# A change to a kernel

A Trainium2 kernel in raw Bass. Each change is traced through the code before it is run; then its result is given, and at the end why.

## The inputs

From the reference program:

~~~python
D_MODEL = 1024
BATCH = 1
SEQ = 512
DEPTH = 1
N_Q_HEADS = 8
N_KV_HEADS = 2
HEAD_DIM = 64
Q_GROUP = N_Q_HEADS // N_KV_HEADS
ATTN_WIDTH = N_Q_HEADS * HEAD_DIM
KV_WIDTH = N_KV_HEADS * HEAD_DIM
WINDOW = 128
BLOCK = 128
N_BUCKETS = 32
MAX_DISTANCE = 128
NEG_INF = -1e30
SSM_WIDTH = D_MODEL // 2
SSM_GROUP = 16
SSM_GROUPS = SSM_WIDTH // SSM_GROUP
SSM_STATE = 64
DT_MIN = 1e-3
DT_MAX = 1e-1
N_BRANCHES = 2
D_FF = 4 * D_MODEL
IN_WIDTH = ATTN_WIDTH + 2 * KV_WIDTH + SSM_WIDTH + N_BRANCHES * D_MODEL
SPLITS = (ATTN_WIDTH, ATTN_WIDTH + KV_WIDTH, ATTN_WIDTH + 2 * KV_WIDTH,
          ATTN_WIDTH + 2 * KV_WIDTH + SSM_WIDTH, ATTN_WIDTH + 2 * KV_WIDTH + SSM_WIDTH + D_MODEL)
RMS_EPS = 1e-6
LRU_WIDTH = D_MODEL
LRU_HEADS = 16
LRU_BLOCK = LRU_WIDTH // LRU_HEADS
CONV_WIDTH = 4
CONV_LEFT = 2
RGLRU_C = 8.0
N_DIR = 2
N_HEADS = 16
N_KV_HEADS_2 = 4
GROUP = N_HEADS // N_KV_HEADS_2
D_FF_2 = ((8 * D_MODEL // 3 + 255) // 256) * 256
N_BRANCH = 2
EPS = 1e-6
def setup_inputs(seed=0):
    out = dict(first_inputs(seed))
    for name, value in second_inputs(seed + 1).items():
        if name != "x":
            out[name + "_2"] = value
    return out
def setup_inputs(seed=0):
    import zlib
    import numpy as np
    out = dict(_drawn_inputs(seed))
    spreads = {}
    factors = {'sinks': 8.0,
     'lam_re': 8.0,
     'b_gate_2': 8.0,
     'conv_b_2': 3.65,
     'lru_ba_2': 8.0,
     'lru_bx_2': 8.0,
     'attn_sink_2': 8.0,
     'norm_ffn_g_2': 2.791}
    for name, (base, spread) in spreads.items():
        noise = np.random.default_rng([zlib.crc32(name.encode()), seed]).standard_normal(out[name].shape)
        drawn = base * np.exp(spread * noise) if base else spread * noise
        out[name] = __import__('jax').numpy.asarray(drawn.astype(out[name].dtype))
    for name, factor in factors.items():
        out[name] = (out[name] * factor).astype(out[name].dtype)
    return out
~~~

## The kernel

This version passes the check below. Parts that the changes do not touch are left out, as marked.

~~~python
import itertools
from contextlib import ExitStack
import numpy as np
import concourse.bass as bass
from concourse import mybir
F32 = mybir.dt.float32
F32R = mybir.dt.float32r
ALU = mybir.AluOpType
ACT = mybir.ActivationFunctionType
AX = mybir.AxisListType
P = 128
D = 1024
T = 512
DC = D // P
# ... lines 15 to 17 left out
SSM_CH = 512
CT = SSM_CH // P
PAIRS = 16
STEP = 4
NB = T // STEP
E0 = 16
E1 = NB // E0
FF1_PARTS = 4
FF1_PART = 8
FF2_CHUNKS = [8, 8, 6]
TILES = 8
RAW = 2
RAW_LATE = 4
RING = 4
AHEAD = 2
# ... lines 33 to 48 left out
SLAB, _n = {}, 0
for _name, _c in _counts:
    SLAB[_name] = _n
# ... lines 52 to 55 left out
for _k in range(12):
    ORDER[SLAB["q"] + _k] = SLAB["q"] + (8 + _k if _k < 4 else _k - 4)
for _k in range(8):
# ... lines 59 to 65 left out
OUT, _n = {}, 0
for _name, _c in _outs:
    OUT[_name] = _n
    _n += _c
MIX_SLAB = {key: SLAB["mix"] + i for i, key in enumerate(STAGE)}
MIX_GATES = [key for key in STAGE if key[0] != "lru"]
# ... lines 72 to 78 left out
for _name, _c in _cols:
# ... lines 80 to 84 left out
MAGIC = 1.5 * 2.0 ** 23
TWO_PI = 2.0 * np.pi
# ... lines 87 to 90 left out
def build(nc, slabs, params, s5p, s5bt, s5b, s5c, bias1, nd2, x_in, out):
    ctx = ExitStack()
    with ctx:
        def sb(name, shape, dt=F32):
            return ctx.enter_context(nc.sbuf_tensor(name, shape, dt))
        def sem(name):
            return ctx.enter_context(nc.semaphore(name))
        raw_fixed = sb("raw", [P, RAW, TILES * P])
        w_hi = sb("w_hi", [P, RING, TILES * P], F32R)
        w_lo = sb("w_lo", [P, RING, TILES * P], F32R)
# ... lines 101 to 105 left out
        R = sb("R", [P, T])
        AR = 25600
        arena = sb("arena", [P, AR])
        def region(at, *shape):
            n = int(np.prod(shape))
            assert at + n <= AR, (at, shape)
            v = arena[:, at:at + n]
            if len(shape) == 2:
                v = v.rearrange("p (a b) -> p a b", a=shape[0])
            if len(shape) == 3:
                v = v.rearrange("p (a b c) -> p a b c", a=shape[0], b=shape[1])
            if len(shape) == 4:
                v = v.rearrange("p (a b c d) -> p a b c d", a=shape[0], b=shape[1], c=shape[2])
            return v
        def col(name, i=0, n=1):
            return par[:, COL[name] + i:COL[name] + i + n]
        ident = col("ident", 0, P)
        ones = col("ones", 0, P)
        X = region(0, DC, T)
        turns, cos_t = region(0, 4 * CT, E1, E0), region(0, CT, 4, NB)
        g_b, turned = region(2048, 2, 4, NB), region(3072, 2, 4, NB)
        st_b = region(24512, 2, 4, NB)
        sin_t = [region(20224 + T * ct, 4, NB) for ct in range(CT)]
        decay_t = [R.rearrange("p (a b) -> p a b", a=4), region(4096, 4, NB)]
        turns_whole = region(20224, 4 * CT, E1, E0)
        win = region(4096, CT, STEP, 2, P)
        ca = region(8192, 2, STEP + 1, PAIRS * 32).rearrange("p t k (q c) -> p t k q c", q=PAIRS)
        b_in = region(13312, 2, PAIRS, 32)
        wst = [b_in, region(2048, 2, PAIRS, 32), region(3072, 2, PAIRS, 32), region(24512, 2, PAIRS, 32)]
# ... lines 135 to 141 stand in the diff
        rho = region(24320, PAIRS)
        rot = region(24336, 4, PAIRS)
        block_ident = region(24448, 32)
        s_w = [region(16896 + PAIRS * i, PAIRS) for i in range(9)]
        f_re, f_sign = region(17040, PAIRS), region(17056, 2, PAIRS)
        a_re, a_sign = region(17088, PAIRS), region(17104, 3, PAIRS)
        Q = region(22272, 4, T)
# ... lines 149 to 186 left out
        mp = ctx.enter_context(nc.psum_tensor("mp", [P, 6, T], F32))
# ... lines 188 to 195 left out
        w_lo_ready = sem("w_lo_ready")
        half_done = sem("half_slab_done")
        out_read = sem("output_read")
# ... lines 199 to 202 left out
        h_val, h_hi_ready, h_lo_ready = sem("h_value"), sem("h_hi_ready"), sem("h_lo_ready")
# ... lines 204 to 219 left out
        z_val, h_norm = sem("z_value"), sem("normalised_value")
# ... lines 221 to 243 left out
        X_AT = {"post1": 0, "post2": 8, "ff2": 16}
# ... lines 245 to 251 left out
        def tokens(i):
            return slice(HALF * i, HALF * i + HALF)
        def tail_bank(i, m):
            return (mp if i else gp)[:, m % 2, tokens(i)]
        def tail_norm(i):
            return mp[:, 5 - i, :]
        START = 4
        TOGETHER = 6
        START_BANKS = 6
        PLACE, FREED, _last = {}, {}, {}
        for _name, _c in _outs:
            for _k in range(_c):
                _o = OUT[_name] + _k
                if _name == "u":
# ... lines 266 to 271 stand in the diff
                    PLACE[_o] = (gp, _k % 2) if _k in (4, 5) else (mp, _k % 6)
                elif _name in ("gate_s", "u2", "g2"):
                    PLACE[_o] = gp, 0
                elif _name in ("u", "k", "v", "q", "gate_a"):
                    PLACE[_o] = gp, (_o + 1) % 2
                elif _name == "mix":
                    PLACE[_o] = gp, (_k + 1) % 2
                else:
                    PLACE[_o] = gp, _o % 2
                _key = (PLACE[_o][0] is gp, PLACE[_o][1])
                FREED[_o] = _last.get(_key, -1) + 1
                _last[_key] = _o
        def bank(name, k):
            tensor, i = PLACE[OUT[name] + k]
            return tensor[:, i, :]
        def freed_by(name, k):
            return FREED[OUT[name] + k]
        SSM_WIN, SSM_IN, SSM_OUT, SSM_LOCAL = 6, [10, 13, 15, 16], [14, 15, 16], 12
        SSM_TABLE, SSM_DECAY = {9: (0, 1), 10: (2, 3)}, [9, 11, 14, 15]
        Y_BANK = [5, 5, 5, 0]
# ... lines 292 to 328 left out
            def run(self, ins):
                self.up(ins)
                self.settle()
# ... lines 332 to 334 left out
        def _(sp):
            for k in (2, 0, 1):
                sp.dma_start(s_w[k], s5p[:, k, 0:PAIRS]).then_inc(s_lam, 16)
# ... lines 338 to 340 left out
            def load_x(q):
                sp.dma_start(X[:, 2 * q:2 * q + 2, :], x_in[:, 2 * q:2 * q + 2, :]).then_inc(s_x[q], 16)
# ... lines 343 to 349 left out
            for n in range(RAW, NSLAB):
                if RAW_LAST[n] >= 0:
                    sp.wait_ge(w_lo_ready, RAW_LAST[n] + 1)
# ... lines 353 to 361 left out
        def _(pool):
            pool.wait_ge(v_done, CT)
            pool.dma_start(bias8, bias1).then_inc(s_bias, 16)
            pool.wait_ge(at_done, len(att1.units))
            pool.dma_start(X, x_in).then_inc(s_x2, 16)
# ... lines 367 to 369 left out
        def _(act):
            S = Tally(act, act_step)
            def split(n):
                if n >= NSLAB:
                    return
                act.wait_ge(s_raw[RAW_BUF[n]], 16 * RAW_USE[n])
                if n >= RING:
                    act.wait_ge(half_done, 2 * (n - RING + 1))
                nc.scalar.activation(w_hi[:, n % RING, :], raw(n), ACT.Copy).then_inc(w_hi_ready, 1)
            def square(kind, c, src):
                dst = sq[c % 2]
                if kind in FOLDED:
                    dst = Fo[:, c, :]
                elif c == 0:
                    dst = ssum
                elif c >= 3:
                    act.wait_ge(sq_added, ADDS * BY_VEC[kind] + c - 2)
                nc.scalar.activation(dst, src, ACT.Square).then_inc(sq_done, 1)
# ... lines 388 to 393 left out
            def normalised(kind, gain, wait, chunks=range(DC)):
                for c in chunks:
                    wait(c)
                    nc.scalar.activation(a_hi[:, c, :], X[:, c, :], ACT.Copy, scale=col(gain, c)).then_inc(a_hi_ready, 1)
# ... lines 398 to 402 left out
            for c in range(DC):
                act.wait_ge(s_x[c // 2], 16)
                nc.scalar.activation(h_hi[:, c, :], X[:, c, :], ACT.Copy, scale=col("g_mix_pre", c)).then_inc(h_hi_ready, 1)
# ... lines 406 to 408 left out
            for c in range(4):
                square("n1", c, X[:, c, :])
            split(2)
            for c in range(4, DC):
                square("n1", c, X[:, c, :])
            split(3)
            root("n1")
            split(4)
            act.wait_ge(disc_vec, 1)
            nc.scalar.activation(s_w[6], s_w[3], ACT.Exp).then_inc(disc_act, 1)
            for c in range(DC):
                act.wait_ge(h_norm, c + 1)
# ... lines 421 to 426 stand in the diff
                act.wait_ge(half_done, 2 * (SLAB[name] + m + 1))
                nc.scalar.activation(dst, bank(name, m) if src is None else src, func, scale=scale).then_inc(out_read, 1)
            def evacuate(name, m):
                if name == "gate_a":
                    take(name, m, gate1[m], func=ACT.Tanh, scale=0.5)
                elif name == "q":
                    take(name, m, Q[:, m, :])
                else:
                    take(name, m, KV[:, "kv".index(name), :])
            def keep_win(k):
                for part in range(2):
                    act.wait_ge(win_turned, 2 * k + part + 1)
                    nc.scalar.activation(win[:, :, STEP - 1 - k, part, :],
                                         mp[:, 2 + part, :].rearrange("p (a b) -> p a b", a=CT), ACT.Copy).then_inc(win_ready, 1)
# ... lines 441 to 443 left out
            def tables(ct):
# ... lines 445 to 449 left out
                nc.scalar.activation(c, c, ACT.Identity, scale=-2.0, bias=col("ones")).then_inc(tab_ready, 1)
            def decays(ct):
# ... lines 452 to 459 left out
                nc.scalar.activation(decay_t[ct % 2][:, :, 0:1], ones[:, 0:4].unsqueeze(2), ACT.Copy, scale=0.0).then_inc(decays_ready, 1)
            def keep_kloc():
                act.wait_ge(kloc_done, 1)
                nc.scalar.activation(kloc.rearrange("p a b c -> p (a b c)"), mp[:, 4, :], ACT.Copy).then_inc(kloc_kept, 1)
            def z_chunk(ct):
                act.wait_ge(y_done, ct + 1)
                nc.scalar.activation(U[:, ct, :].rearrange("p (b s) -> p s b", s=STEP),
                                     mp[:, Y_BANK[ct], :].rearrange("p (s b) -> p s b", s=STEP), ACT.Gelu_apprx_tanh).then_inc(z_val, 1)
                act.wait_ge(z_val, ct + 1)
                nc.scalar.activation(h_hi[:, 4 + ct, :], U[:, ct, :], ACT.Copy).then_inc(h_hi_ready, 1)
            sign_c()
            act.wait_ge(out_read, OUT["k"])
# ... lines 472 to 478 stand in the diff
                        act.wait_ge(st_ready, min(n - SLAB["gate_a"] - 3, CT - 1))
# ... lines 480 to 485 stand in the diff
                        decays(SSM_DECAY.index(n))
                    if n == SSM_LOCAL:
                        keep_kloc()
                    if n in SSM_OUT:
                        z_chunk(SSM_OUT.index(n))
                    n += 1
            def attention(A, slab0, gate, values_late=False):
                def keep_values():
                    for pp in range(A.pairs):
                        act.wait_ge(vt_done, pp + 1 + (A.u0 > 0))
                        nc.scalar.activation(A.vt[:, pp, :, :].rearrange("p a b -> p (a b)"), mp[:, 3 + pp, :],
                                             ACT.Copy).then_inc(vt_ready, 1)
                def exponentials(u):
                    row = mini[u % 3]
                    lo, hi = A.span(u)
                    act.wait_ge(nb_ready, A.u0 + u + 1)
                    nc.scalar.activation(row[:, 3, :], row[:, 2, :], ACT.Exp)
                    for h in range(4):
                        L = A.logit[u % 2][:, h, lo:hi]
# ... lines 505 to 518 left out
                def probs_t(u, some):
                    for g, j, _ in A.chunks[u][some]:
                        act.wait_ge(pt_done, g + 1)
                        nc.scalar.activation(A.pt[:, j, :], mp[:, 3 + g % 2, :], ACT.Copy).then_inc(pt_ready, 1)
# ... lines 523 to 540 left out
            def gate_s(u):
# ... lines 542 to 545 left out
            for j in range(COUNT["glu"]):
                split(SLAB["glu"] + AHEAD + j)
                for m in (2 * j, 2 * j + 1):
                    act.wait_ge(half_done, 2 * SLAB["glu"] + m + 1)
                    if m >= 2:
                        act.wait_ge(out_read, OUT["glu"] + m - 1)
                    nc.scalar.activation(tmp[m % 2], gp[:, (OUT["glu"] + m) % 2, :], ACT.Sigmoid).then_inc(glu_sig, 1)
                    act.wait_ge(out_read, OUT["glu"] + m + 1)
# ... lines 554 to 560 left out
            for k in range(DC):
# ... lines 562 to 564 left out
                act.wait_ge(half_done, 2 * (SLAB["out"] + k + 1))
# ... lines 566 to 572 left out
            def ff1_part(p, last=False):
                n0 = SLAB["ff"] + PART1 * p
                for k in range(FF1_PART):
# ... lines 576 to 579 left out
                    act.wait_ge(h_val, V_AT["ff"] + FF1_PART * p + k + 1)
# ... lines 581 to 583 left out
                for m in range(DC):
# ... lines 585 to 587 left out
                    if last:
                        act.wait_ge(out_read, OUT["ff"] + PART1 * p + FF1_PART + m + 1)
# ... lines 590 to 601 left out
            for c in range(DC):
                act.wait_ge(h_norm, NORMALISED_AT + c + 1)
# ... lines 604 to 616 left out
            def mix_gate(kind, t):
                g, row = MIX_GATES.index((kind, t)), "ba".index(kind[1])
                if t:
                    act.wait_ge(gate_used, MIX_GATES.index((kind, t - 1)) + 1)
                act.wait_ge(half_done, 2 * (MIX_SLAB[kind, t] + 1))
                sigmoid = (kind, t) in AFTER_ROOTS
                nc.scalar.activation(tmp[row], bank("mix", g), ACT.Sigmoid if sigmoid else ACT.Tanh,
                                     bias=col("b_gate" if sigmoid else "b_half", 8 - 8 * row + t),
                                     scale=1.0 if sigmoid else 0.5).then_inc(out_read, 1)
# ... lines 626 to 628 left out
            def sigmoids(j, i):
# ... lines 630 to 632 left out
                for q, (kind, name, d) in enumerate((("decay", "ba", 0), ("input", "bx", 0), ("decay", "ba", 1), ("input", "bx", 1))):
# ... lines 634 to 636 left out
                    else:
                        act.wait_ge(half_done, 2 * (MIX_SLAB["lru", j] + 1))
                    nc.scalar.activation(tile[kind][:, d, :], mp[:, o % 6, :], ACT.Sigmoid,
                                         bias=col(name, 8 * d + t)).then_inc(lru_sig, 1)
# ... lines 641 to 694 left out
            for k in range(DC):
                if k < DC + AHEAD - START_OUT2:
                    split(SLAB["out2"] + START_OUT2 + k)
                act.wait_ge(out_read, OUT["out2"] + k + 1)
                xc = X[:, k, :]
                nc.scalar.activation(h_hi[:, k, :], xc, ACT.Copy, scale=col("g_ffn2", k)).then_inc(h_hi_ready, 1)
# ... lines 701 to 703 left out
            def ff2_part(part, chunks, slab0):
                o0 = OUT["ff2"] + slab0 - SLAB["ff2"]
                for c in range(chunks):
                    if slab0 + c > SLAB["ff2"]:
                        split(slab0 + AHEAD + 2 * c)
                    act.wait_ge(out_read, o0 + 2 * c + 1)
# ... lines 710 to 716 left out
                for m in range(TAIL if last else DC):
                    split(slab0 + AHEAD + 2 * chunks + m)
                    if last:
                        act.wait_ge(out_read, o0 + 2 * chunks + m + 1)
# ... lines 721 to 723 left out
            for i in range(2):
                for m in range(TAIL, DC):
# ... lines 726 to 728 left out
                    nc.scalar.activation(sq[m % 2][:, tokens(i)], X[:, m, tokens(i)], ACT.Square).then_inc(sq_done, 1)
# ... lines 730 to 734 left out
        def _(dve):
            V = Tally(dve, vec_step)
            TT, TS, STT = dve.tensor_tensor, dve.tensor_scalar, dve.scalar_tensor_tensor
            def split(n):
                if n >= NSLAB:
                    return
                dve.wait_ge(w_hi_ready, n + 1)
                TT(w_lo[:, n % RING, :], raw(n), w_hi[:, n % RING, :].bitcast(F32),
                   ALU.subtract).then_inc(w_lo_ready, 1)
            def take(name, k, half=None):
                dve.wait_ge(half_done, 2 * (SLAB[name] + k + 1) if half is None else 2 * SLAB[name] + half)
# ... lines 746 to 765 left out
            def a_low(name, c, src, gain=None, skip=0):
                dve.wait_ge(a_hi_ready, A_AT[name] + skip + c + 1)
                hi, lo = a_hi[:, c, :].bitcast(F32), a_lo[:, c, :]
                if gain is None:
                    TT(lo, src, hi, ALU.subtract).then_inc(a_lo_ready, 1)
                else:
                    STT(out=lo, in0=src, scalar=gain, in1=hi, op0=ALU.mult, op1=ALU.subtract).then_inc(a_lo_ready, 1)
            def h_low(count, chunk, src, gain=None):
                dve.wait_ge(h_hi_ready, count + 1)
                hi, lo = at(h_hi, chunk).bitcast(F32), at(h_lo, chunk)
                if gain is None:
                    TT(lo, src, hi, ALU.subtract).then_inc(h_lo_ready, 1)
                else:
                    STT(out=lo, in0=src, scalar=gain, in1=hi, op0=ALU.mult, op1=ALU.subtract).then_inc(h_lo_ready, 1)
# ... lines 780 to 783 left out
            lr, li, dt, ld, ang, tmp5, mag, sn, cs = s_w
# ... lines 785 to 787 left out
            V.run(TT(ang, li, dt, ALU.mult))
            V.run(TS(tmp5, ang, 1.0 / TWO_PI, MAGIC, ALU.mult, ALU.add))
            V.run(TS(tmp5, tmp5, -MAGIC, None, ALU.add))
            V.run(STT(out=ang, in0=tmp5, scalar=-C1, in1=ang, op0=ALU.mult, op1=ALU.add))
            V.run(STT(out=ang, in0=tmp5, scalar=-C2, in1=ang, op0=ALU.mult, op1=ALU.add))
            STT(out=ang, in0=tmp5, scalar=-C3, in1=ang, op0=ALU.mult, op1=ALU.add).then_inc(disc_vec, 1)
            dve.wait_ge(disc_vec, 1)
            dve.wait_ge(s_par, 16)
            for c in range(DC):
                dve.wait_ge(s_x[c // 2], 16)
                h_low(H_AT["x1"] + c, c, X[:, c, :], col("g_mix_pre", c))
                if c == 1:
                    split(0)
            split(1)
            fold_squares("n1", 0)
            split(2)
# ... lines 804 to 809 stand in the diff
            dve.wait_ge(rms_spread, NORM["n1"] + 1)
            V.run(dve.tensor_copy(R[:, :], mp[:, 5, :]))
            def keep_u(m):
                TT(U[:, m, :].rearrange("p (s b) -> p s b", s=STEP), take("u", m).rearrange("p (b s) -> p s b", s=STEP),
                   R[:, :].rearrange("p (b s) -> p s b", s=STEP), ALU.mult).then_inc(out_read, 1)
            def normalised(c):
                if c >= 2:
                    dve.wait_ge(a_lo_ready, c - 1)
                STT(out=tmp[c % 2], in0=X[:, c, :], scalar=col("g_mix_pre", c), in1=R[:, :], op0=ALU.mult,
                    op1=ALU.mult).then_inc(h_norm, 1)
# ... lines 820 to 822 left out
            for c in range(1, DC):
                normalised(c)
                a_low("n1", c - 1, tmp[(c - 1) % 2])
                if c == 1:
                    split(5)
                if c == 3:
                    keep_u(2)
# ... lines 830 to 850 stand in the diff
            V.up(TT(rho, rho, rho, ALU.mult))
            V.run(TS(cs, cs, -2.0, 1.0, ALU.mult, ALU.add))
            V.up(TT(a_re, mag, cs, ALU.mult))
            V.run(TT(a_sign[:, 1, :], mag, sn, ALU.mult))
            V.up(TT(mag, lr, lr, ALU.mult))
            V.up(TT(cs, li, li, ALU.mult))
            V.up(TS(a_sign[:, 0, :], a_sign[:, 1, :], -1.0, None, ALU.mult))
            V.up(TS(a_sign[:, 2, :], a_sign[:, 1, :], -1.0, None, ALU.mult))
            V.run(TS(dt, a_re, -1.0, None, ALU.add))
# ... lines 860 to 882 left out
            def c_power(k):
                if k == 1:
                    dve.wait_ge(c_signed, 1)
                    dve.wait_ge(win_turned, 2 * STEP - 2)
                product(ca[:, :, k], ca[:, :, k - 1], a_re, a_sign[:, 1:3, :], (pr_c, pr_d)).then_inc(ca_ready, 1)
                dve.wait_ge(ca_ready, k)
            def all_turns():
# ... lines 890 to 893 left out
                TT(turns, turns, turns_whole, ALU.subtract).then_inc(turns_ready, 1)
# ... lines 895 to 922 left out
            def turn_states(ct):
# ... lines 924 to 927 left out
                V.up(TT(st_b[:, 0], st_b[:, 0], turned[:, 0], ALU.subtract))
                TT(st_b[:, 1], st_b[:, 1], turned[:, 1], ALU.add).then_inc(st_ready, 1)
                dve.wait_ge(st_ready, ct + 1)
            def z_low(ct):
                h_low(H_AT["last_z"] if ct == CT - 1 else H_AT["z"] + ct, 4 + ct, U[:, ct, :])
            after = {n: [] for n in range(SLAB["gate_s"])}
            for k in range(STEP):
                after[4 + k].append(lambda k=k: by_state(k))
                after[8 + k].append(lambda k=k: c_power(k + 1))
            after[7].append(all_turns)
            after[13].append(local_skip)
            for ct, (n_scan, n_turn) in enumerate(((11, 12), (13, 14), (15, 16), (16, 17))):
                after[n_scan].append(lambda ct=ct: scan_states(ct))
# ... lines 941 to 948 stand in the diff
                def logits(u):
                    row, L = mini[u % 3], A.logit[u % 2]
                    b, pp, hp = A.units[u]
                    lo, hi = A.span(u)
                    if u >= 2:
                        dve.wait_ge(pt_done, A.done[u - 2])
                    for i, p, h4, slot in A.lanes(u):
                        dve.wait_ge(sc_done, 4 * (A.u0 + u) + i + 1)
                        sc, head = A.scores(i)[:, lo:hi], 4 * (2 * pp + p) + h4
                        if A.name:
                            STT(out=L[:, slot, lo:hi], in0=sc, scalar=0.125, in1=bias8[:, head, lo:hi], op0=ALU.mult,
                                op1=ALU.add).then_inc(lane_read, 1)
                        else:
                            STT(out=L[:, slot, lo:hi], in0=nd8[:, lo:hi], scalar=8.0 * 2.0 ** (-8.0 * (head + 1) / 16),
# ... lines 963 to 971 left out
                    TT(pairs(row[:, 2, :]), sink, pairs(row[:, 1, :]), ALU.add).then_inc(nb_ready, 1)
                def inverse_sums(u):
                    row = mini[u % 3]
                    dve.wait_ge(ex_done, A.u0 + u + 1)
                    V.run(TT(row[:, 5, :], row[:, 3, :], row[:, 4, :], ALU.add))
                    dve.reciprocal(row[:, 5, :], row[:, 5, :]).then_inc(inv_ready, 1)
                def scaled_probs(u):
                    L = A.logit[u % 2]
                    lo, hi = A.span(u)
# ... lines 981 to 986 left out
                def outputs_low(u):
                    dve.wait_ge(h_hi_ready, H_AT["y1"] + u + 1)
                    TT(A.of_heads(h_lo, u), by_heads(mp[:, 5, 0:2 * P]), A.of_heads(h_hi, u).bitcast(F32),
                       ALU.subtract).then_inc(h_lo_ready, 1)
# ... lines 991 to 1009 left out
            def evacuate(name, m, dst):
                split(SLAB[name] + AHEAD + m)
                TT(dst, take(name, m), R[:, :], ALU.mult).then_inc(out_read, 1)
# ... lines 1013 to 1019 left out
            for j in range(COUNT["branch_a"]):
                split(SLAB["branch_a"] + AHEAD + j)
                for m in (2 * j, 2 * j + 1):
                    src = take("branch_a", m, half=m + 1)
                    dve.wait_ge(out_read, OUT["gate_a"] + m + 1)
                    STT(out=gate1[m], in0=gate1[m], scalar=1.0, in1=src, op0=ALU.add,
                        op1=ALU.mult).then_inc(out_read, 1)
            for j in range(COUNT["glu"]):
                split(SLAB["glu"] + AHEAD + j)
                for m in (2 * j, 2 * j + 1):
                    dve.wait_ge(glu_sig, m + 1)
                    TT(U[:, m, :], U[:, m, :], tmp[m % 2], ALU.mult).then_inc(out_read, 1)
                    h_low(H_AT["z2"] + m, m, U[:, m, :])
            for j in range(COUNT["branch_s"]):
                split(SLAB["branch_s"] + AHEAD + j)
                for m in (2 * j, 2 * j + 1):
                    src = take("branch_s", m, half=m + 1)
                    dve.wait_ge(out_read, OUT["gate_s"] + m + 1)
                    STT(out=tmp[m % 2], in0=gate2[m], scalar=1.0, in1=src, op0=ALU.add,
                        op1=ALU.mult).then_inc(out_read, 1)
                    dve.wait_ge(out_read, OUT["branch_s"] + m + 1)
                    TT(gate1[m], gate1[m], tmp[m % 2], ALU.add).then_inc(m_val, 1)
                    a_low("merged", m, gate1[m], 0.5)
            for k in range(DC):
# ... lines 1044 to 1048 left out
                TS(Y[:, k, :], take("out", k), col("g_mix_post", k), None, ALU.mult).then_inc(out_read, 1)
            def updates(kind, nxt, pre, scale, fourth):
                first = X_AT[kind]
                def add(c):
                    dve.wait_ge(scaled, first + c + 1)
                    TT(X[:, c, :], X[:, c, :], tmp[c % 2], ALU.add).then_inc(x_new, 1)
                def scaled_by_rms(c):
                    if c >= 2:
                        dve.wait_ge(x_new, first + c - 1)
# ... lines 1058 to 1073 left out
            dve.wait_ge(out_read, OUT["out"] + DC)
# ... lines 1075 to 1079 left out
            def ff1_part(p, last=False):
                s0 = PART1 * p
# ... lines 1082 to 1086 left out
                for k in range(FF1_PART):
# ... lines 1088 to 1091 left out
                    TT(tmp[k % 2], take("ff", s0 + k), R[:, :], ALU.mult).then_inc(out_read, 1)
                    dve.wait_ge(out_read, OUT["ff"] + s0 + k + 1)
# ... lines 1094 to 1097 left out
                for m in range(DC):
# ... lines 1099 to 1104 left out
                    if p == 0:
                        dve.tensor_copy(Fo[:, m, :], src).then_inc(out_read, 1)
                    else:
                        TT(Fo[:, m, :], Fo[:, m, :], src, ALU.add).then_inc(out_read, 1)
            lam = col("lam", 0, 16)
            r = [spc[:, i, :] for i in range(12)]
            def decay_constants():
# ... lines 1112 to 1123 left out
                TS(decay_tanh, r[5], 4.0, 0.0, ALU.mult, ALU.max).then_inc(decay_ready, 1)
            for p in range(FF1_PARTS):
                if p == 1:
                    V.run(TS(r[0], lam, -1.0, None, ALU.mult))
                    V.run(TT(r[1], r[0], lam, ALU.min))
                    TS(r[0], r[0], 0.0, None, ALU.max).then_inc(spc_val, 1)
# ... lines 1130 to 1133 left out
            dve.wait_ge(out_read, OUT["ff"] + PART1 * FF1_PARTS)
# ... lines 1135 to 1140 left out
            for m in range(START):
                TT(Q2[:, m, :], take("q2", m), R[:, :], ALU.mult).then_inc(out_read, 1)
            def normalised2(c):
                if c >= 2:
                    dve.wait_ge(h_lo_ready, H_AT["xn"] + c - 1)
                STT(out=tmp[c % 2], in0=X[:, c, :], scalar=col("g_mix2", c), in1=R[:, :], op0=ALU.mult,
                    op1=ALU.mult).then_inc(h_norm, 1)
# ... lines 1148 to 1159 left out
            def inputs2(u):
# ... lines 1161 to 1166 left out
                dve.wait_ge(out_read, OUT["u2"] + u + 1)
# ... lines 1168 to 1179 left out
            def apply_gate(kind, t):
                y = (Q2 if kind == "zb" else G2)[:, t, :]
                dve.wait_ge(out_read, MIX_OUT[kind, t] + 1)
# ... lines 1183 to 1251 left out
            for k in range(DC):
# ... lines 1253 to 1257 left out
                TT(xc, xc, take("out2", k), ALU.add).then_inc(out_read, 1)
# ... lines 1259 to 1263 left out
            def ff2_part(part, chunks, slab0):
                s0 = slab0 - SLAB["ff2"]
                for c in range(chunks):
                    for e in range(2):
                        if s0 + 2 * c + e:
                            split(slab0 + AHEAD + 2 * c + e)
                        TT(tmp[e], take("ff2", s0 + 2 * c + e), R[:, :], ALU.mult).then_inc(out_read, 1)
                    dve.wait_ge(out_read, OUT["ff2"] + s0 + 2 * c + 2)
# ... lines 1272 to 1275 left out
                for m in range(TAIL if part == len(FF2_CHUNKS) - 1 else DC):
                    split(slab0 + AHEAD + 2 * chunks + m)
                    src = take("ff2", s0 + 2 * chunks + m)
                    TT(X[:, m, :], X[:, m, :], src, ALU.add).then_inc(out_read, 1)
# ... lines 1280 to 1283 left out
            def tail_add(i, m):
                dve.wait_ge(half_done, 2 * LAST_SLAB + 2 * TAIL + 2 * i + m - TAIL + 1)
                TT(X[:, m, tokens(i)], X[:, m, tokens(i)], tail_bank(i, m), ALU.add).then_inc(tail_added, 1)
# ... lines 1287 to 1313 left out
        def _(pe):
            def gemm(name, k, tiles, outs, x_hi, x_lo, ready=None, first=None, then={}):
                n = SLAB[name] + k
                pe.wait_ge(w_lo_ready, n + 1)
                for e in range(outs):
                    m = (outs * k if first is None else first) + e
                    dst = bank(name, m)
                    if freed_by(name, m) > 0:
                        pe.wait_ge(out_read, freed_by(name, m))
                    for t in range(tiles):
                        if ready:
                            ready(t)
                        cols = slice((e * tiles + t) * P, (e * tiles + t + 1) * P)
                        hi, lo = w_hi[:, n % RING, cols], w_lo[:, n % RING, cols]
                        pe.matmul(dst, hi, x_hi(t), start=t == 0, stop=False)
                        pe.matmul(dst, hi, x_lo(t), start=False, stop=False)
                        ins = pe.matmul(dst, lo, x_hi(t), start=False, stop=t == tiles - 1)
# ... lines 1331 to 1336 stand in the diff
                return a_lo[:, t, :]
            def h(t):
                return h_hi[:, t, :]
            def hl(t):
                return h_lo[:, t, :]
            def first_squares(kind):
                pe.wait_ge(sq_added, ADDS * (BY_VEC[kind] + 1))
                for b in range(T // P):
                    pe.matmul(mp[:, 5, b:b + 1], ssum[:, b * P:(b + 1) * P], ones[:, 0:1], start=b == 0, stop=False,
                              skip_group_check=True)
            def last_square(kind):
                pe.wait_ge(sq_done, 8 * NORM[kind] + DC)
                for b in range(T // P):
                    ins = pe.matmul(mp[:, 5, b:b + 1], sq[(DC - 1) % 2][:, b * P:(b + 1) * P], ones[:, 0:1], start=False,
                                    stop=True, skip_group_check=True)
                ins.then_inc(rms_sum, 1)
            def mean_square(kind):
                first_squares(kind)
                last_square(kind)
            def mean_of_folded(kind):
                pe.wait_ge(sq_folded, FOLDS * (FOLDED[kind] + 1))
                for c in range(2):
                    for b in range(T // P):
                        ins = pe.matmul(mp[:, 5, b:b + 1], Fo[:, c, b * P:(b + 1) * P], ones[:, 0:1],
                                        start=c == 0 and b == 0, stop=c == 1, skip_group_check=True)
                ins.then_inc(rms_sum, 1)
            def keep_clock(name, count):
                pe.wait_ge(w_lo_ready, SLAB[name] + 1)
                for _ in range(count):
                    pe.matmul(mp[:, 4, :], w_hi[:, SLAB[name] % RING, 0:P], h(0), start=True, stop=True)
            def spread(kind):
                pe.wait_ge(rms_inverted, NORM[kind] + 1)
                for b in range(T // P):
                    ins = pe.transpose(mp[:, 5, b * P:(b + 1) * P], by_token[:, b:b + 1].to_broadcast([P, P]), ident)
                ins.then_inc(rms_spread, 1)
            def a_stage(name, k, ready=None, then={}):
                gemm(name, k, 8, 1, a, al, ready, then=then)
            def start_stage(name, kind, count, together=DC, then={}, at_hand=()):
# ... lines 1375 to 1377 left out
                for c, e in order:
                    if e == 0:
                        pe.wait_ge(a_lo_ready, A_AT[kind] + c + 1)
                    if c == 0:
                        pe.wait_ge(w_lo_ready, SLAB[name] + e + 1)
                        if freed_by(name, e) > 0:
                            pe.wait_ge(out_read, freed_by(name, e))
                    place, cols = (SLAB[name] + e) % RING, slice(c * P, (c + 1) * P)
                    hi, lo = w_hi[:, place, cols], w_lo[:, place, cols]
# ... lines 1387 to 1389 left out
                    if c == DC - 1:
                        ins.then_inc(half_done, 2)
# ... lines 1392 to 1404 left out
            def inputs(ct):
                pe.wait_ge(out_read, OUT["u"] + CT)
                pe.wait_ge(win_ready, 2 * STEP)
# ... lines 1408 to 1416 left out
            def local_products():
                pe.wait_ge(ca_ready, STEP - 1)
# ... lines 1419 to 1426 left out
            def outputs(ct):
                pe.wait_ge(kloc_ready, 1)
                pe.wait_ge(ca_ready, STEP)
# ... lines 1430 to 1434 left out
                bank = Y_BANK[ct]
# ... lines 1436 to 1453 left out
            def attention(A, between, begin=None):
                def scores(u):
                    b, pp, _ = A.units[u]
                    lo, hi = A.span(u)
                    k_lo, k_hi = A.keys(u)
                    for i, p, h4, _ in A.lanes(u):
# ... lines 1460 to 1462 left out
                        pe.matmul(A.scores(i)[:, lo:hi], A.q[rows, 4 * pp + h4, b * P:(b + 1) * P],
                                  A.kt[rows, A.k0 + pp, k_lo:k_hi], start=True, stop=True).then_inc(sc_done, 1)
# ... lines 1465 to 1471 left out
                if A.name:
                    pe.wait_ge(z_val, CT - 1)
                pe.wait_ge(vt_ready, A.pairs + (A.u0 > 0))
                for u in range(n):
                    b, pp, _ = A.units[u]
                    pe.wait_ge(probs_ready, A.u0 + u + 1)
                    for x, (g, j, kb) in enumerate(A.chunks[u]):
# ... lines 1479 to 1482 left out
                        for h in range(4):
                            ins = pe.transpose(mp[:, 3 + g % 2, h * P:(h + 1) * P],
                                               A.logit[u % 2][:, h, j * P:(j + 1) * P], ident)
# ... lines 1486 to 1489 left out
                    if u:
                        pe.wait_ge(*((h_lo_ready, H_AT["y1"] + u) if A.name else (at_copied, u)))
                    for x, (g, j, kb) in enumerate(A.chunks[u]):
                        pe.wait_ge(pt_ready, g + 1)
                        for p in range(2):
                            ins = pe.matmul(mp[HD * p:HD * p + HD, 5, 0:2 * P], A.vt[:, pp, kb, HD * p:HD * p + HD],
                                            A.pt[:, j, 2 * P * p:2 * P * (p + 1)], start=x == 0,
                                            stop=x == len(A.chunks[u]) - 1, skip_group_check=True)
                    ins.then_inc(at_done, 1)
# ... lines 1499 to 1505 stand in the diff
                gemm("u", n, 8, 1, a, al)
                if 0 <= n - SSM_WIN < STEP:
                    turn_win(n - SSM_WIN)
                if n == SSM_LOCAL:
                    local_products()
                if n in SSM_IN:
                    inputs(SSM_IN.index(n))
                if n in SSM_OUT:
                    outputs(SSM_OUT.index(n))
            pe.wait_ge(v_read, CT)
            pe.wait_ge(out_read, OUT["gate_a"] + 7)
            transpose_values(att1)
            attention(att1, lambda u: a_stage("gate_s", u) if u < len(att1.units) else None)
            outputs(CT - 1)
            pe.wait_ge(h_lo_ready, H_AT["y1"] + len(att1.units))
            for j in range(COUNT["branch_a"]):
                gemm("branch_a", j, 4, 2, h, hl)
            pe.wait_ge(h_lo_ready, H_AT["last_z"] + 1)
            for j in range(COUNT["glu"]):
                gemm("glu", j, 4, 2, lambda t: h(4 + t), lambda t: hl(4 + t))
            for j in range(COUNT["branch_s"]):
                gemm("branch_s", j, 4, 2, h, hl,
                     (lambda t: pe.wait_ge(h_lo_ready, H_AT["z2"] + t + 1)) if j == 0 else None)
            for k in range(DC):
                a_stage("out", k, a_wait("merged") if k == 0 else None,
                        then={5: lambda: first_squares("post1")} if k == DC - 1 else {})
            keep_clock("ff", 1)
            last_square("post1")
            keep_clock("ff", 2)
            spread("post1")
            keep_clock("ff", 12)
            def ff1_part(p, last=False):
# ... lines 1538 to 1545 stand in the diff
            for p in range(FF1_PARTS):
                ff1_part(p, last=p == FF1_PARTS - 1)
            keep_clock("q2", 5)
            last_square("post2")
            keep_clock("q2", 2)
            spread("post2")
            keep_clock("q2", 10)
            start_stage("q2", "n3", START, TOGETHER, {START - 2: lambda: mean_of_folded("n3")})
            for k in range(START, DC):
                a_stage("q2", k, then={1: lambda: spread("n3")} if k == START else {})
# ... lines 1556 to 1558 left out
            def begin2(scores):
                pe.wait_ge(out_read, OUT["v2"])
# ... lines 1561 to 1564 left out
            def values2():
                pe.wait_ge(out_read, OUT["v2"] + 2)
# ... lines 1567 to 1569 left out
            def inputs2(u):
                if u == 0:
                    pe.wait_ge(h_lo_ready, H_AT["xn"] + DC)
# ... lines 1573 to 1578 left out
            def recurrence_gates(j):
                n = MIX_SLAB["lru", j]
                pe.wait_ge(w_lo_ready, n + 1)
                for q in range(8):
# ... lines 1583 to 1588 left out
                    t, cols = o // 4, slice(q * P, (q + 1) * P)
                    hi, lo = w_hi[:, n % RING, cols], w_lo[:, n % RING, cols]
                    pe.matmul(mp[:, o % 6, :], hi, a(t), start=True, stop=False)
                    pe.matmul(mp[:, o % 6, :], hi, al(t), start=False, stop=False)
                    ins = pe.matmul(mp[:, o % 6, :], lo, a(t), start=False, stop=True)
                    if q < 7:
                        ins.then_inc(lg_done, 1)
                    else:
                        ins.then_inc(half_done, 2)
# ... lines 1598 to 1600 left out
                else:
                    mix_slab((kind, t))
            pe.wait_ge(lru_sig, 4 * DC)
            at_hand = [(c, e) for e in (0, 1) for c in range(4)] + [(c, e) for e in (0, 1) for c in (4, 5)]
            at_hand += [(c, e) for e in range(2, START_OUT2) for c in range(DC - 2)]
            start_stage("out2", "m2", START_OUT2, at_hand=at_hand)
            for k in range(START_OUT2, DC):
# ... lines 1608 to 1614 stand in the diff
                    gemm("ff2", s0 + 2 * chunks + m, chunks, 1, a, al,
                         (lambda t: pe.wait_ge(a_lo_ready, A_AT["ff2"] + 8 * part + t + 1)) if m == 0 else None)
            for part, chunks in enumerate(FF2_CHUNKS):
                ff2_part(part, chunks, part * PART2)
            def tail_slab(i, m, then={}):
                n = LAST_SLAB + m
                pe.wait_ge(w_lo_ready, n + 1)
                dst = tail_bank(i, m)
                if i == 0:
                    pe.wait_ge(out_read, freed_by("ff2", n - SLAB["ff2"]))
                for t in range(LAST):
                    cols = slice(t * P, (t + 1) * P)
                    hi, lo = w_hi[:, n % RING, cols], w_lo[:, n % RING, cols]
                    pe.matmul(dst, hi, a_hi[:, t, tokens(i)], start=t == 0, stop=False)
                    pe.matmul(dst, hi, a_lo[:, t, tokens(i)], start=False, stop=False)
                    ins = pe.matmul(dst, lo, a_hi[:, t, tokens(i)], start=False, stop=t == LAST - 1)
                    if t in then:
                        then[t]()
                ins.then_inc(half_done, 1)
# ... lines 1634 to 1662 left out
def lay_out(v):
    f = {k: np.asarray(a)[0] if a.ndim > 1 and a.shape[0] == 1 else np.asarray(a) for k, a in v.items()}
    stream = []
    def put(tiles):
        tiles = tiles.reshape(-1, tiles.shape[-3], P, P)
        per = tiles.shape[1] if tiles.shape[1] > 4 else 8
        tiles = tiles.reshape(-1, per, P, P)
# ... lines 1670 to 1718 left out
    cols = {
# ... lines 1720 to 1779 left out
~~~

## The check

Each version is built for the chip and then run in the instruction-level simulator with its race detector on. The run must end, and the outputs must be finite and agree with the reference within bounds. A version can fail by a data race, a semaphore race, a deadlock, NaN or inf, wrong values, a read of memory that it has not written, or a refusal by the build. The simulator fills memory that was never written with NaN and refuses most reads of bytes that still belong to an earlier tile. The race detector takes semaphore waits and drains, with what follows from them, as order. Queue order serves between TensorE's matmuls and transposes, except in the row-tile case below; on another engine it does not order a compute instruction's write after an earlier compute instruction's read, whatever the distance. It also counts as data races, when nothing orders them, two engines on one PSUM bank and 32-partition quadrant, reads included; two matmuls from different row tiles of one tiling mode into one bank and quadrant; and two Pool instructions in which different Q7 cores both read or both write the same 16 partitions, the cores being counted from each operand's start partition. A wait on an engine's compute instruction covers its earlier compute instructions. Most reads of SBUF or PSUM bytes last written under another tensor's name are refused, padding included.

## Change 1, to the kernel above

~~~diff
--- before.py
+++ after.py
@@ -135,7 +135,7 @@
         kloc = region(14336, CT, STEP, 32)
         pr_a, pr_b = region(14848, 2, PAIRS, 32), region(15872, 2, PAIRS, 32)
         pr_c, pr_d = wst[1], wst[2]
-        turn0, turn1 = R[:, 0:256].rearrange("p (a b) -> p a b", a=PAIRS), R[:, 256:384].rearrange("p (a b) -> p a b", a=PAIRS)
+        turn0, turn1 = region(8704, PAIRS, E0), region(8960, PAIRS, E1)
         U = region(17152, CT, T)
         KV = region(19200, 2, T)
         gate1 = [region(14848 + T * m, T) for m in range(4)] + [region(20224 + T * m, T) for m in range(3)] + [R[:, :]]
@@ -266,6 +266,8 @@
                     PLACE[_o] = (mp, _k - 2) if _k >= 2 else (gp, _k)
                 elif _name in ("ff", "q2") and 2 <= _k < START_BANKS:
                     PLACE[_o] = mp, _k - 2
+                elif _name == "ff" and FF1_PART <= _k < FF1_PART + 2:
+                    PLACE[_o] = mp, _k - FF1_PART
                 elif _name == "v2":
                     PLACE[_o] = (mp, 5) if _k else (gp, 0)
                 elif _name == "out2":
@@ -421,6 +423,9 @@
                 nc.scalar.activation(a_hi[:, c, :], tmp[c % 2], ACT.Copy).then_inc(a_hi_ready, 1)
                 if c == 0:
                     split(5)
+                if c == 3:
+                    split(6)
+            split(7)
             nc.scalar.activation(s_w[7], s_w[4], ACT.Sin).then_inc(disc_act, 1)
             nc.scalar.activation(s_w[8], s_w[4], ACT.Sin, scale=0.5).then_inc(disc_act, 1)
             def take(name, m, dst, src=None, func=ACT.Copy, scale=1.0):
@@ -472,7 +477,6 @@
             n = SLAB["k"]
             for name in ("k", "v", "q", "gate_a"):
                 for m in range(COUNT[name]):
-                    split(n + AHEAD)
                     if n == SLAB["gate_a"]:
                         act.wait_ge(win_state, STEP)
                     if n >= SLAB["gate_a"] + 4:
@@ -480,6 +484,8 @@
                     evacuate(name, m)
                     if 0 <= n - SSM_WIN < STEP:
                         keep_win(n - SSM_WIN)
+                    if SLAB["k"] < n < SLAB["gate_s"] - 1:
+                        split(n + AHEAD + 1)
                     for ct in SSM_TABLE.get(n, ()):
                         tables(ct)
                     if n in SSM_DECAY:
@@ -804,6 +810,19 @@
             fold_squares("n1", 1)
             fold_squares("n1", 2)
             split(3)
+            V.run(TS(rot[:, 1, :], ang, STEP / TWO_PI, None, ALU.mult))
+            V.run(TS(rot[:, 2, :], rot[:, 1, :], MAGIC, -MAGIC, ALU.add, ALU.add))
+            V.run(TT(rot[:, 1, :], rot[:, 1, :], rot[:, 2, :], ALU.subtract))
+            V.run(TS(rot[:, 3, :], rot[:, 1, :], float(E0), None, ALU.mult))
+            V.run(TS(rot[:, 2, :], rot[:, 3, :], MAGIC, -MAGIC, ALU.add, ALU.add))
+            V.run(TT(rot[:, 3, :], rot[:, 3, :], rot[:, 2, :], ALU.subtract))
+            for row, turn, n in ((turn0, 1, E0), (turn1, 3, E1)):
+                whole = pr_a[:, 0, 0:PAIRS, 0:n] if n == E0 else pr_a[:, 1, 0:PAIRS, 0:n]
+                V.run(TT(row, rot[:, turn, :].unsqueeze(2).to_broadcast([P, PAIRS, n]),
+                         col("iota", 0, n).unsqueeze(1).to_broadcast([P, PAIRS, n]), ALU.mult))
+                V.run(TS(whole, row, MAGIC, -MAGIC, ALU.add, ALU.add))
+                V.run(TT(row, row, whole, ALU.subtract))
+            V.run(dve.tensor_reduce(block_ident, ident.rearrange("p (a c) -> p c a", a=4), AX.X, ALU.add))
             dve.wait_ge(rms_root, NORM["n1"] + 1)
             dve.reciprocal(by_token, by_token).then_inc(rms_inverted, 1)
             split(4)
@@ -830,21 +849,7 @@
                 if c == 6:
                     keep_u(3)
             a_low("n1", DC - 1, tmp[(DC - 1) % 2])
-            dve.wait_ge(out_read, OUT["u"] + CT)
-            dve.wait_ge(h_norm, DC)
-            V.run(TS(rot[:, 1, :], ang, STEP / TWO_PI, None, ALU.mult))
-            V.run(TS(rot[:, 2, :], rot[:, 1, :], MAGIC, -MAGIC, ALU.add, ALU.add))
-            V.run(TT(rot[:, 1, :], rot[:, 1, :], rot[:, 2, :], ALU.subtract))
-            V.run(TS(rot[:, 3, :], rot[:, 1, :], float(E0), None, ALU.mult))
-            V.run(TS(rot[:, 2, :], rot[:, 3, :], MAGIC, -MAGIC, ALU.add, ALU.add))
-            V.run(TT(rot[:, 3, :], rot[:, 3, :], rot[:, 2, :], ALU.subtract))
-            for row, turn, n in ((turn0, 1, E0), (turn1, 3, E1)):
-                whole = pr_a[:, 0, 0:PAIRS, 0:n] if n == E0 else pr_a[:, 1, 0:PAIRS, 0:n]
-                V.run(TT(row, rot[:, turn, :].unsqueeze(2).to_broadcast([P, PAIRS, n]),
-                         col("iota", 0, n).unsqueeze(1).to_broadcast([P, PAIRS, n]), ALU.mult))
-                V.run(TS(whole, row, MAGIC, -MAGIC, ALU.add, ALU.add))
-                V.run(TT(row, row, whole, ALU.subtract))
-            V.run(dve.tensor_reduce(block_ident, ident.rearrange("p (a c) -> p c a", a=4), AX.X, ALU.add))
+            split(6)
             dve.wait_ge(disc_act, 4)
             V.up(TT(rho, mag, mag, ALU.mult))
             V.run(TT(cs, cs, cs, ALU.mult))
@@ -941,8 +946,10 @@
                 after[n_turn].append(lambda ct=ct: turn_states(ct))
             for ct in range(2):
                 after[SSM_OUT[ct] + 2].append(lambda ct=ct: z_low(ct))
+            split(7)
             for n in range(SLAB["k"], SLAB["gate_s"]):
-                split(n + AHEAD)
+                if SLAB["k"] < n < SLAB["gate_s"] - 1:
+                    split(n + AHEAD + 1)
                 for piece in after[n]:
                     piece()
             def attention(A, between, first=None):
@@ -1331,6 +1338,23 @@
                         if t in then:
                             then[t]()
                     ins.then_inc(half_done, 2 // outs)
+            def late_tile(name, first, tiles, x_hi, x_lo, ready):
+                for some in (range(tiles - 1), (tiles - 1,)):
+                    for e in range(2):
+                        n, dst = SLAB[name] + first + e, bank(name, first + e)
+                        if some[0] == 0:
+                            pe.wait_ge(w_lo_ready, n + 1)
+                            if freed_by(name, first + e) > 0:
+                                pe.wait_ge(out_read, freed_by(name, first + e))
+                        for t in some:
+                            ready(t)
+                            cols = slice(t * P, (t + 1) * P)
+                            hi, lo = w_hi[:, n % RING, cols], w_lo[:, n % RING, cols]
+                            pe.matmul(dst, hi, x_hi(t), start=t == 0, stop=False)
+                            pe.matmul(dst, hi, x_lo(t), start=False, stop=False)
+                            ins = pe.matmul(dst, lo, x_hi(t), start=False, stop=t == tiles - 1)
+                        if t == tiles - 1:
+                            ins.then_inc(half_done, 2)
             def a(t):
                 return a_hi[:, t, :]
             def al(t):
@@ -1499,7 +1523,7 @@
             pe.wait_ge(s_par, 16)
             gemm("u", 0, 8, 1, h, hl, lambda t: pe.wait_ge(h_lo_ready, H_AT["x1"] + t + 1))
             gemm("u", 1, 8, 1, h, hl)
-            gemm("u", 2, 8, 1, h, hl, then={1: lambda: mean_of_folded("n1"), 5: lambda: spread("n1")})
+            gemm("u", 2, 8, 1, h, hl, then={0: lambda: mean_of_folded("n1"), 4: lambda: spread("n1")})
             gemm("u", 3, 8, 1, h, hl)
             start_stage("k", "n1", 2)
             for n in range(SLAB["q"], SLAB["gate_s"]):
@@ -1538,8 +1562,11 @@
                 s0, h0 = PART1 * p, H_AT["ff"] + FF1_PART * p
                 for k in range(0 if p else START, FF1_PART):
                     a_stage("ff", s0 + k, then={} if p or k > START else {1: lambda: spread("n2")})
-                for m in range(DC):
-                    gemm("ff", s0 + FF1_PART + m, FF1_PART, 1, h, hl,
+                k0 = s0 + FF1_PART
+                if p == 0:
+                    late_tile("ff", k0, FF1_PART, h, hl, lambda t: pe.wait_ge(h_lo_ready, h0 + t + 1))
+                for m in range(0 if p else 2, DC):
+                    gemm("ff", k0 + m, FF1_PART, 1, h, hl,
                          (lambda t: pe.wait_ge(h_lo_ready, h0 + t + 1)) if m == 0 else None,
                          then={5: lambda: first_squares("post2")} if last and m == DC - 1 else {})
             start_stage("ff", "n2", START, TOGETHER, {START - 2: lambda: mean_of_folded("n2")})
@@ -1608,7 +1635,7 @@
                 a_stage("out2", k)
             def ff2_part(part, chunks, s0):
                 for k in range(2 * chunks):
-                    then = {0: {4: lambda: mean_square("n4")}, 1: {0: lambda: spread("n4")}}.get(s0 + k, {})
+                    then = {0: {6: lambda: mean_square("n4")}, 1: {0: lambda: spread("n4")}}.get(s0 + k, {})
                     gemm("ff2", s0 + k, 8, 1, h, hl,
                          (lambda t: pe.wait_ge(h_lo_ready, H_AT["n4"] + t + 1)) if s0 + k == 0 else None, then=then)
                 for m in range(TAIL if part == len(FF2_CHUNKS) - 1 else DC):
~~~

### Trace

1. Inventory, in diff order.
- `turn0`, `turn1` leave `R` for arena 8704..8960 and 8960..9088.
- `PLACE` puts "ff" outputs 8 and 9 on `mp` 0 and 1.
- ACT gains early `split(6)` (at c == 3) and `split(7)`.
- The ACT loop drops `split(n + AHEAD)` from its top and puts `split(n + AHEAD + 1)` after `evacuate` and `keep_win`.
- DVE: the `rot`/`turn` block moves ahead of the `rms_root` wait. Two waits go (`out_read`, `h_norm`), and `split(6)`, `split(7)` come in.
- The DVE loop uses `split(n + AHEAD + 1)` before its pieces.
- PE gains `late_tile` for the first two second-half slabs of ff part 0. The `then` keys of u2 and of ff2 slab 0 move.

2. Turn buffers. E0 = 16 and E1 = 128/16 = 8, so 256 and 128 floats. `ca` spans 8192..13312, and `ca[:, 0, 1]` is 8704..9216, so the new rows lie in it. Could `c_power(1)` overwrite them before `all_turns` uses them? `after[7]` holds `all_turns` and `after[8]` holds `c_power(1)`. The reading lines 890 to 893 are left out; the printed last step, `TT(turns, turns, turns_whole, ALU.subtract)`, consumes their results. Where `Fo`, which holds the n1 squares, lies is not printed, so an overlap with 8704 cannot be decided. No finding rests on it.

3. Removed waits. `dve.wait_ge(h_norm, DC)` guarded reads of `R` before `turn0` wrote there. `turn0` no longer writes `R`. DVE also runs `a_low("n1", DC - 1, ...)`, which waits for the eighth `a_hi_ready`, and ACT gives that only after `act.wait_ge(h_norm, c + 1)` with c = 7. That h_norm increment follows `keep_u(3)` at c == 6 on DVE, so both removed waits are implied. `ang` is settled by `dve.wait_ge(disc_vec, 1)`, and `ident` and `iota` by the `s_par` wait.

4. Early splits. ACT `split(6)` needs `half_done` >= 2*(6-4+1) = 6, meaning slabs 0..2. PE u2 needs `sq_folded` and `rms_inverted`, both produced before the normalising loop. ACT `split(7)` needs 8, which u3 gives, and u3 needs only slab 3. DVE `split(6)` needs `w_hi_ready` 7, already raised at ACT c == 3. These proceed.

5. ff banks and `late_tile`. Output 8 goes to mp 0, last used by ff output 2; output 9 to mp 1, last used by ff output 3. `FREED` is recomputed in the same loop, so the waits are OUT["ff"]+3 and +4. The two accumulation groups are open in different banks, so neither start clears the other's bits; the Trainium skill puts a zero region at one bank. Slabs 8 and 9 of ff lie in different ring slots, and `half_done` rises 2 then 2 in slab order. The loop resumes at m = 2. Operands are the same kinds as in `gemm`. The feeding split lines in `ff1_part` are left out; nothing printed shows a cycle.

6. Slab numbers for the main loop. "u" has four slabs (`gemm("u", 0..3)`), k = 4, v = 5, q = 6..9 (512/128), gate_a = 10..17 and gate_s = 18. `SSM_WIN = 6` and the 12 reordered slabs from q agree. The old loop split 6..19. The new one does 6 and 7 early, then n = 5..16 gives 8..19, so every slab is covered once.

7. Does moving ACT's split behind its waits create a cycle with DVE's split at the top? At iteration n, DVE `split(n + 3)` waits `w_hi_ready` >= n+4, which ACT raises only after its own waits at n.
- n = 5: ACT evacuates v (`half_done` 12) and then does `split(8)`. PE's `start_stage` needs only `a_lo_ready` and slabs 4 and 5. DVE follows.
- n = 6..9: ACT `keep_win(n - 6)` uses `by_state(n - 6)`, a DVE piece of n - 2, already past.
- n = 10: ACT waits `win_state` 4, whose last piece `by_state(3)` is in DVE n = 7. It holds.

8. From n = 14 ACT has `act.wait_ge(st_ready, min(n - SLAB["gate_a"] - 3, CT - 1))` ahead of `evacuate`. `st_ready` is raised by `turn_states`, placed by the pairs (11,12), (13,14), (15,16), (16,17).
- n = 14: ACT needs 1, from DVE n = 12. DVE 12 needs only ACT 12's `split(15)`. Fine.
- n = 15: ACT needs 2, from DVE n = 14, which needs ACT 14's `split(17)`. Fine.
- n = 16: ACT needs min(3, 3) = 3, from `turn_states(2)` in `after[16]`. DVE n = 16 first runs `split(19)`, since 4 < 16 < 17, and that executes `dve.wait_ge(w_hi_ready, 20)`.

9. Can anything else raise `w_hi_ready` to 20? Each `split` on ACT raises it once in slab order. Through n = 15 ACT has split 0..18, a count of 19. The twentieth is `split(19)` at ACT n = 16, printed after `evacuate(name, m)`, which stands after the `st_ready` wait. Can anything else raise `st_ready` to 3? In `turn_states` one increment belongs to each ct, and ct = 2 is the third. So ACT waits for DVE's piece of n = 16, and DVE waits for ACT's split of n = 16. In the old order ACT did `split(18)` before the `st_ready` wait, which broke the circle.

10. Remaining places. Moving u2's `then` keys to 0 and 4 starts the mean earlier in PE order; its producers on ACT and DVE do not need u2. Moving `mean_square("n4")` to tile 6 still precedes `spread("n4")` in the next slab.

11. Weighing. The circle at n = 16 is certain on every schedule, because both queues are in order and each blocked wait stands before the other's only increment. An unseen `Fo` overlap is only possible. The forecast is a deadlock between ACT on `st_ready` 3 and DVE on `w_hi_ready` 20.

Verdict before the run: it deadlocks (chance of passing: 3 in 100).

### Result

The version deadlocked.

~~~text
DeadlockException: Deadlock detected!
simulate(): machine quiescent with 10 timeline(s) still parked — deadlock:
  Core 0: DVE waits for ACT, ACT waits for DVE.
  Core 0: DVE is stuck at I-2649 (TensorTensor, kernel.py:748): w_hi_ready (Sem113) is 19 and must be >= 20. ACT I-775 (Activation, kernel.py:380) would add 1, but comes 3 instructions after I-771, where ACT is stuck; 212 more instructions would add to it.
  Core 0: ACT is stuck at I-771 (EventSemaphore, just before kernel.py:433): states_ready (Sem151) is 2 and must be >= 3. DVE I-2655 (TensorTensor, kernel.py:934) would add 1, but comes 4 instructions after I-2649, where DVE is stuck; 1 more instruction would add to it.
  Core 0: SP is stuck at I-103 (DMACopy, kernel.py:342): w_lo_ready (Sem114) is 19 and must be >= 20. DVE I-2649 (TensorTensor, kernel.py:748) would add 1, but DVE is stuck at it; 212 more instructions would add to it.
  Core 0: PL is stuck at I-546 (DMACopy, kernel.py:368): attention_done (Sem166) is 0 and must be >= 8. PE I-5945 (Matmult, kernel.py:1519) would add 1, but comes 147 instructions after I-5783, where PE is stuck; 23 more instructions would add to it.
  Core 0: PE is stuck at I-5783 (Event
~~~

## Trying a fix

Steps 8 and 9 found it: ACT's `st_ready` wait is stuck at 2 of 3, DVE's `split(19)` at `w_hi_ready` 19 of 20. ACT must issue `split(19)` before that wait; other iterations keep their order. The message's PE line is cut.

~~~diff
--- before.py
+++ after.py
@@ -480,4 +480,6 @@
                     if n == SLAB["gate_a"]:
                         act.wait_ge(win_state, STEP)
+                    if n == SLAB["gate_s"] - 2:
+                        split(n + AHEAD + 1)
                     if n >= SLAB["gate_a"] + 4:
                         act.wait_ge(st_ready, min(n - SLAB["gate_a"] - 3, CT - 1))
@@ -485,5 +487,5 @@
                     if 0 <= n - SSM_WIN < STEP:
                         keep_win(n - SSM_WIN)
-                    if SLAB["k"] < n < SLAB["gate_s"] - 1:
+                    if SLAB["k"] < n < SLAB["gate_s"] - 2:
                         split(n + AHEAD + 1)
                     for ct in SSM_TABLE.get(n, ()):
~~~

At n = 16 ACT's `split(19)` now asks for `half_done` 32, which slab 15 has already given, and for its raw slab; then DVE can reach `turn_states(2)`. Each slab is still split once, in order. The risk lies beyond the old stop: `late_tile` meets left-out splits in `ff1_part`, and the new turn rows might overlap an unprinted buffer. Nothing printed shows such a fault, so a pass is more likely than not. Chance of passing: 80 in 100.

The patched version passed the check.

The run confirms that issuing `split(19)` ahead of the `st_ready` wait opens the circle; the patched version was not run on a chip. The patch cures the fault. It gives up the later split at n = 16, where `evacuate` now queues behind it. "ACT must issue `split(19)` before that wait" is too strong: DVE's `split(19)` could instead follow `turn_states(2)`.

## Why change 1 failed

Two in-order streams deadlock when each stands at a wait whose next increment lies behind the other's blocked wait. The Trainium skill's page on debugging hangs names an unsatisfiable set of semaphore waits as a usual cause of a hang, so a chip would hang too (not run).

Before the change, `split(n + AHEAD)` stood at the head of both loops, so at n = 16 ACT's `split(18)` preceded its `st_ready` wait and met DVE's `split(18)`.

The trace in hindsight. Steps 8 and 9 decided it.

Two side claims are false. Step 7, "PE's `start_stage` needs only `a_lo_ready` and slabs 4 and 5": it also waits on `out_read` where `freed_by` exceeds 0. Outputs k and v reuse the gp banks of u outputs 1 and 0, so the thresholds are 2 and 1. Step 11, "the other's only increment": the message counts 212 further increments for `w_hi_ready` and 1 for `states_ready`; the needed one is the next, and all lie behind the stuck waits.

Step 2 left the place of `Fo` open, and step 5 the split lines of `ff1_part`. The patched version, with those lines as they are, passed the check, so neither makes it fail in the simulator; the place of `Fo` stays unprinted.

To carry over. When a producer's step moves behind one of its own waits, check in every iteration whether the engine that raises that wait's semaphore first waits for the moved step; run the last iterations too, where the schedule's pairs fall differently.
